# A change to a kernel

A Trainium2 kernel in raw Bass. Each change is traced through the code before it is run; then its result is given, and at the end why.

## The inputs

From the reference program:

~~~python
D_MODEL = 1024
BATCH = 1
SEQ = 256
DEPTH = 2
CHUNK = 64
Q_BLOCK = 128
LN_EPS = 1e-5
DEEPNORM_ALPHA = (2 * DEPTH) ** 0.25
DEEPNORM_BETA = (8 * DEPTH) ** -0.25
D_FF = 2816
FFN_RES = 0.5
H_A = 8
HD_A = 64
ROT_A = HD_A // 4
ROPE_THETA = 500000.0
A_W = H_A * 2 * HD_A
H_B = 16
P_B = 64
D_INNER = H_B * P_B
G_B = 2
N_B = 128
CONV_B = 4
CONV_DIM = D_INNER + 2 * G_B * N_B
H_C = 16
HD_C = 64
C_W = H_C * HD_C
N_BRANCH = 3
BR_W = 1024
_SEGMENTS = (A_W, A_W, A_W, D_INNER, CONV_DIM, H_B, C_W, C_W, C_W, N_BRANCH * D_MODEL)
SPLIT_POINTS = tuple(int(v) for v in np.cumsum(_SEGMENTS)[:-1])
N_IN = int(sum(_SEGMENTS))
DEPTH_2 = 1
D_MIX = D_MODEL
HEAD_DIM = 64
GDN_HEADS = (D_MIX // 2) // HEAD_DIM
GDN_WIDTH = GDN_HEADS * HEAD_DIM
CONV_K = 4
SWA_Q_HEADS = (D_MIX // 2) // HEAD_DIM
SWA_KV_HEADS = 2
SWA_GROUP = SWA_Q_HEADS // SWA_KV_HEADS
SWA_Q_WIDTH = SWA_Q_HEADS * HEAD_DIM
SWA_KV_WIDTH = SWA_KV_HEADS * HEAD_DIM
WINDOW = 128
BLOCK = 128
N_GROUPS = 4
def setup_inputs(seed=0):
    out = dict(first_inputs(seed))
    for name, value in second_inputs(seed + 1).items():
        if name != "x":
            out[name + "_2"] = value
    return out
def setup_inputs(seed=0):
    import zlib
    import numpy as np
    out = dict(_drawn_inputs(seed))
    spreads = {}
    factors = {'gate_bias': 8.0,
     'diff_lambda': 3.077,
     'diff_subln_g': 8.0,
     'ssm_conv_b': 7.289,
     'ssm_D': 8.0,
     'ssm_norm_g': 8.0,
     'b_ada_2': 4.749,
     'gdn_out_norm_2': 3.968,
     'q_norm_2': 8.0,
     'k_norm_2': 8.0,
     'sinks_2': 64.0,
     'b_group_2': 24.557,
     'b_router_2': 27.769}
    for name, (base, spread) in spreads.items():
        noise = np.random.default_rng([zlib.crc32(name.encode()), seed]).standard_normal(out[name].shape)
        drawn = base * np.exp(spread * noise) if base else spread * noise
        out[name] = jnp.asarray(drawn.astype(out[name].dtype))
    for name, factor in factors.items():
        out[name] = (out[name] * factor).astype(out[name].dtype)
    return out
~~~

## The kernel

This version passes the check below. Parts that the changes do not touch are left out, as marked.

~~~python
from contextlib import ExitStack
import numpy as np
import concourse.bass as bass
from concourse import mybir
F32 = mybir.dt.float32
F32R = mybir.dt.float32r
I32 = mybir.dt.int32
ACT = mybir.ActivationFunctionType
ALU = mybir.AluOpType
AX = mybir.AxisListType
P = 128
TT = 2
TOK = P * TT
# ... lines 14 to 24 left out
HA, HDA, ROT_A = 8, 64, 16
# ... lines 26 to 28 left out
HC, HDC = 16, 64
# ... lines 30 to 37 left out
W2 = dict(qkv=0, z=3 * G2W, ab=4 * G2W, sq=4 * G2W + 2 * H2, skv=5 * G2W + 2 * H2)
# ... lines 39 to 42 left out
R_XBC, R_GATES, R_QKC, R_MT, R_BRT, ROOM = 2048, 5192, 6984, 7240, 13128, 17224
R_SPARE = ROOM - D
CONSTS = {}
def shape_constants():
    p = np.arange(P)[:, None]
    j = np.arange(P)[None, :]
    parts = [
        ("ident", p == j),
# ... lines 51 to 73 left out
    at, cols = 0, []
# ... lines 75 to 81 left out
def build(nc, A, out, stop=99):
# ... lines 83 to 102 left out
    room = sb("room", [P, ROOM])
    ps = ctx.enter_context(nc.psum_tensor("ps", [P, 8, 512], F32))
    def const(name, rows=P):
        at, n = CONSTS[name]
        return consts[0:rows, at:at + n]
    ident = const("ident")
    def view(t, at, *dims):
        n = int(np.prod(dims))
        names = " ".join(f"d{i}" for i in range(len(dims)))
        return t[:, at:at + n].rearrange(f"p ({names}) -> p {names}", **{f"d{i}": d for i, d in enumerate(dims)})
# ... lines 113 to 115 left out
    brT = [over(f"brT_{part}", [P, KT, TOK], "room", R_BRT + 2048 * i) for i, part in enumerate(("hi", "lo"))]
# ... lines 117 to 123 left out
    def view_bank(b, *dims):
        names = " ".join(f"d{i}" for i in range(len(dims)))
        n = int(np.prod(dims))
        return ps[:, b, 0:n].rearrange(f"p ({names}) -> p {names}", **{f"d{i}": d for i, d in enumerate(dims)})
# ... lines 128 to 187 left out
    class ToFeatures:
# ... lines 189 to 194 left out
        def pe(self, pe, kp, bank):
            for kk in range(2):
                for t in range(TT):
                    k, at = 2 * kp + kk, kk * TOK + t * P
                    ins = pe.transpose(ps[:, bank, at:at + P], self.src[:, t, k * P:(k + 1) * P], ident)
            ins.then_inc(feat_turned, 1)
        def act(self, act, kp, bank):
            act.wait_ge(feat_turned, self.value(kp))
            nc.scalar.copy(self.dst[0][:, 2 * kp:2 * kp + 2, :], view_bank(bank, 2, TOK)).then_inc(feat_rounded, 1)
        def dve(self, dve, kp, bank):
            dve.wait_ge(feat_rounded, self.value(kp))
            k = slice(2 * kp, 2 * kp + 2)
            nc.vector.tensor_tensor(self.dst[1][:, k, :], view_bank(bank, 2, TOK), self.dst[0][:, k, :], ALU.subtract).then_inc(feat_split, 1)
# ... lines 208 to 225 left out
    class Dense:
# ... lines 227 to 251 left out
        def pe(self, pe, c, half, tiles=(0, 1)):
# ... lines 253 to 279 left out
        def source(self, part):
            b = self.banks[part]
            return ps[:, b:b + 1, 0:self.n] if self.kind == "tok" else view_bank(b, 2, TOK)
# ... lines 283 to 291 left out
    class Gated:
# ... lines 293 to 313 left out
        def down_pieces(self, u, c):
            def pieces(slot, i):
                rows = self.down_rows(u if i is None else i * 2 + u, c)
                return (raw[slot][:, 0:512], rows[:, 0:512]), (raw[slot][:, 512:], rows[:, 512:])
# ... lines 318 to 353 left out
        def pe(self, pe):
# ... lines 355 to 366 left out
            def turn_hidden(u, i):
                for t in range(TT):
                    pe.wait_ge(hid_done, self.halves(u, t, i))
                    for k in range(2):
                        ins = pe.transpose(ps[:, 6 + t, k * P:(k + 1) * P], hid[:, t, k * P:(k + 1) * P], ident)
                    ins.then_inc(hid_turned, 1)
            def down_half(ch, c, t, first):
                w = [v[:] for v in (hi[ch.hi_slot], lo[ch.slot])]
                for half in range(2):
                    cols = slice(half * 512, (half + 1) * 512)
# ... lines 377 to 477 left out
    class ModulationPieces:
# ... lines 479 to 481 left out
        rows = room[0:72, R_SPARE:R_SPARE + P]
# ... lines 483 to 485 left out
        def load_columns(self, act):
            at = 0
            for name, n in (("c_2", KT), ("b_ada_2", 6 * KT), ("norm_mix_2", KT), ("norm_ffn_2", KT)):
                act.dma_start(self.rows[at:at + n], A[name].rearrange("z (k p) -> (z k) p", p=P)).then_inc(self.rows_par, 16)
                at += n
        def turn_pe(self, pe):
            pe.wait_ge(self.rows_par, 64)
            pe.transpose(ps[:, 7, 0:72], self.rows, ident[0:72, 0:72]).then_inc(self.turned, 1)
# ... lines 494 to 498 left out
    class Gap:
# ... lines 500 to 505 left out
        def rows(self, k):
            return room[:, k * ADA_COLS:(k + 1) * ADA_COLS]
        def sp(self, sp, k):
# ... lines 509 to 511 left out
            sp.dma_start(self.rows(k), w[:, k, at:at + ADA_COLS]).then_inc(pieces.full[k % 2], 16)
        def pool(self, pool):
            for k in range(KT):
                pool.wait_ge(pieces.full[k % 2], (self.first * 4 + k // 2 + 1) * 16)
                if k == 0:
                    pool.wait_ge(pieces.turned, 2)
                    await_at_least(pool, pieces.summed, self.first)
                    nc.gpsimd.tensor_scalar(pieces.acc, self.rows(k), cols2[:, k:k + 1], None, ALU.mult).then_inc(pieces.multiplied, 1)
                else:
                    nc.gpsimd.tensor_scalar(self.rows(k), self.rows(k), cols2[:, k:k + 1], None, ALU.mult)
                    pool.drain()
                    nc.gpsimd.tensor_tensor(pieces.acc, pieces.acc, self.rows(k), ALU.add).then_inc(pieces.multiplied, 1)
# ... lines 524 to 534 left out
    class Norm:
        def __init__(self, l, nth, source, r, g, b, before, gap, turned=True):
# ... lines 537 to 548 left out
        def dve(self, dve):
# ... lines 550 to 567 left out
            dve.wait_ge(ln_squared, n)
            V.tensor_scalar(small[:, 30:31], small[:, 29:30], 1.0 / D, LN_EPS, ALU.mult, ALU.add)
            V.tensor_scalar(small[:, 31:32], mv[:, 1:2], LN_EPS, None, ALU.add).then_inc(pow_asked, 1)
            V.scalar_tensor_tensor(out=y[:, 1, :], in0=x[:, 1, :], scalar=mv[:, 0:1], in1=ln_par[:, 0, :], op0=ALU.subtract, op1=ALU.mult)
            dve.drain()
            dve.wait_ge(pow_done, self.power)
            for q in range(4):
                c = slice(q * D // 4, (q + 1) * D // 4)
                for t in range(TT):
                    ins = V.scalar_tensor_tensor(out=x[:, t, c], in0=y[:, t, c], scalar=small[:, 32 + t:33 + t], in1=ln_par[:, 1, c],
                                                 op0=ALU.mult, op1=ALU.add)
                ins.then_inc(ln_done, 1)
            if self.toT is not None:
                for kp in range(4):
                    self.toT.dve(dve, kp, kp)
            if self.gap is not None:
                self.gap.dve(dve)
        def pool(self, pool):
            pool.wait_ge(pow_asked, self.power)
            nc.gpsimd.tensor_tensor(small[:, 32:34], small[:, 30:32], const("minus_half")[:, 0:2], ALU.pow).then_inc(pow_done, 1)
        def pe(self, pe):
            if self.gap is not None:
                self.gap.pe(pe)
            if self.toT is not None:
                for kp in range(4):
                    pe.wait_ge(ln_done, self.number * 4 + kp + 1)
                    self.toT.pe(pe, kp, kp)
        def act(self, act):
            n, spare = self.number + 1, room[:, R_SPARE:R_SPARE + D]
            act.wait_ge(ln_added, n)
            nc.scalar.activation(spare, x[:, 0, :], ACT.Identity, scale=-1.0 / D, accum_out=small[:, 28:29]).then_inc(ln_mean, 1)
            act.drain()
            nc.scalar.activation(spare, x[:, 0, :], ACT.Square, bias=small[:, 28:29], accum_out=small[:, 29:30]).then_inc(ln_squared, 1)
            if self.toT is not None:
                for kp in range(4):
                    self.toT.act(act, kp, kp)
    w_mix = lambda l: layer_of(A["w_mix_in"], l)
    half_added, gate_par = sem("branch_added"), sem("gate_par")
    class Merge:
        def __init__(self, l, nth, r):
            self.l, self.nth, self.r = l, nth, r
            self.wb = A["w_branch"][l:l + 1, r].rearrange("z k n -> (z k) n")
            self.gates = merged if nth == 0 else view(room, R_GATES, TT, D)
            self.gate, self.branch = [], []
        def plan_gate(self, half):
            def bias(pe, half=half):
                pe.wait_ge(gate_par, (self.l * 3 + self.nth + 1) * 16)
                for t in range(TT):
                    pe.matmul(ps[:, self.gate[half].banks[t], :], const("ones", 1), gate_row[:, half * 512:(half + 1) * 512], start=True, stop=False)
            self.gate.append(Dense("tok", w_mix(self.l), C_G + self.r * D + half * 512, 512, xT, bias=bias, evacs=(2, 0)))
            return self.gate[-1]
        def plan_branch(self, half, gate):
            self.branch.append(Dense("tok", self.wb, half * 512, 512, brT, gate=gate, evacs=(0, 2)))
            return self.branch[-1]
        def load(self, pool):
            pool.dma_start(gate_row[:], A["gate_bias"][self.l:self.l + 1, self.r, :]).then_inc(gate_par, 16)
        def added(self, half):
            return self.l * 4 + (self.nth - 1) * 2 + half + 1
        def act(self, act, half):
            cols = slice(half * 512, (half + 1) * 512)
            b = self.gate[half]
            act.wait_ge(used, b.done)
            if self.nth == 2:
                act.wait_ge(half_added, self.added(half) - 2)
            for t in range(TT):
                nc.scalar.activation(self.gates[:, t, cols], ps[:, b.banks[t], :], ACT.Sigmoid).then_inc(evac_act, 1)
        def dve(self, dve, half):
            cols = slice(half * 512, (half + 1) * 512)
            b = self.branch[half]
            dve.wait_ge(used, b.done)
            dve.wait_ge(evac_act, self.gate[half].evac_act)
            for t in range(TT):
                nc.vector.tensor_tensor(self.gates[:, t, cols], self.gates[:, t, cols], ps[:, b.banks[t], :], ALU.mult).then_inc(evac_dve, 1)
            if self.nth:
                dve.drain()
                nc.vector.tensor_tensor(merged[:, :, cols], merged[:, :, cols], self.gates[:, :, cols], ALU.add).then_inc(half_added, 1)
    class DiffAttention:
        par, lam_sum, lam_exp = sem("a_par"), sem("a_lam_sum"), sem("a_lam_exp")
        roped, q_turned, k_turned, qT_done, kT_done = (sem(f"a_{n}") for n in ("roped", "q_turned", "k_turned", "qT", "kT"))
        scored, masked, exped, mixed = sem("a_scored"), sem("a_masked"), sem("a_exped"), sem("a_mixed")
# ... lines 648 to 654 stand in the diff
        sq = view(room, R_BRT + 3680, TT, P)
        pr = view(room, R_BRT + 3936, 2, HDA)
        w = [scratch[:, 384 * e:384 * (e + 1)] for e in range(2)]
        wT = [view(scratch, 768 + 384 * e, 3, P) for e in range(2)]
        s0, s1 = ([sm[:, a:b].rearrange("p (m k) -> p m k", m=2) for sm in (room[:, R_BRT + 2048 + 768 * e:R_BRT + 2816 + 768 * e] for e in range(2))]
                  for a, b in ((0, 256), (256, 768)))
        squares = st[:, 0:16]
        subln = vecs[:, 0:2 * HDA]
        lam4 = view(vecs, 128, 4, HDA)
        def __init__(self, l):
            self.l = l
            plan.powers += 1
            self.power = plan.powers
        def nth(self, h):
            return self.l * HA + h + 1
        def load(self, pool):
            pool.dma_start(self.subln, A["diff_subln_g"][self.l:self.l + 1, :].partition_broadcast(P)).then_inc(self.par, 16)
            pool.dma_start(vecs[:, 128:384], A["diff_lambda"].rearrange("l a d -> l (a d)")[self.l:self.l + 1, :].partition_broadcast(P)).then_inc(self.par, 16)
        def pool(self, pool):
            pool.wait_ge(pow_asked, self.power)
            nc.gpsimd.tensor_tensor(self.st[:, 32:48], self.st[:, 16:32], const("minus_half")[:, 0:16], ALU.pow).then_inc(pow_done, 1)
        def turn_heads(self, pe, h):
            if h == 0:
                pe.wait_ge(self.roped, self.l + 1)
# ... lines 679 to 688 stand in the diff
            pe.wait_ge(self.qT_done, self.nth(h))
            pe.wait_ge(self.kT_done, self.nth(h))
            await_at_least(pe, self.masked, self.nth(h - 1))
# ... lines 692 to 698 stand in the diff
            pe.wait_ge(self.mixed, self.nth(h))
            for b in range(3):
                ins = pe.transpose(ps[:, self.BANK_Q, b * P:(b + 1) * P], self.w[h % 2][:, b * P:(b + 1) * P], ident)
            ins.then_inc(self.w_turned, 1)
        def outputs(self, pe, h):
            pe.wait_ge(self.wT_done, self.nth(h))
            out, wT, v = view_bank(self.BANK_K, 2, P), self.wT[h % 2], self.qkv[:, 2, :, h * P:(h + 1) * P]
            pe.matmul(out[:, 0, :], wT[:, 0, :], v[:, 0, :], start=True, stop=True)
            pe.matmul(out[:, 1, :], wT[:, 1, :], v[:, 0, :], start=True, stop=False)
            pe.matmul(out[:, 1, :], wT[:, 2, :], v[:, 1, :], start=False, stop=True).then_inc(self.out_done, 1)
        def act_lambda(self, act):
            act.wait_ge(self.lam_sum, self.l + 1)
# ... lines 711 to 717 stand in the diff
            at = 0
            for t in range(TT):
                keys = (t + 1) * P
                for m in range(2):
                    c = 2 * t + m
                    ins = nc.scalar.activation(self.sm[e][:, at:at + keys], self.sm[e][:, at:at + keys], ACT.Exp,
                                               bias=self.hs[e][:, c:c + 1], accum_out=self.hs[e][:, 4 + c:5 + c])
                    at += keys
            ins.then_inc(self.exped, 1)
        def act_wT(self, act, h):
            act.wait_ge(self.w_turned, self.nth(h))
            nc.scalar.copy(self.wT[h % 2], view_bank(self.BANK_Q, 3, P)).then_inc(self.wT_done, 1)
        def act_out(self, act, h):
            act.wait_ge(self.out_done, self.nth(h))
            out = view_bank(self.BANK_K, TT, P)
            nc.scalar.copy(br[:, :, h * P:(h + 1) * P], out)
            for t in range(TT):
                ins = nc.scalar.activation(self.sq[:, t, :], out[:, t, :], ACT.Square, accum_out=self.squares[:, 2 * h + t:2 * h + t + 1])
            ins.then_inc(self.squared, 1)
        def dve_rope(self, dve):
            V, half = nc.vector, ROT_A // 2
            for t in range(TT):
                maps = self.qkv[:, 0:2, t, :].rearrange("p j (m d) -> p j m d", d=HDA)
                a, b = maps[:, :, :, 0:half], maps[:, :, :, half:ROT_A]
                cos, sin = (bc(const(c)[:, t * half:(t + 1) * half].unsqueeze(1).unsqueeze(1), [P, 2, 16, half]) for c in ("cos_a", "sin_a"))
                ac, bs, bcs, as_ = (view(room, R_BRT + 256 * (4 * t + i), 2, 16, half) for i in range(4))
                V.tensor_tensor(ac, a, cos, ALU.mult)
                V.tensor_tensor(bs, b, sin, ALU.mult)
                V.tensor_tensor(bcs, b, cos, ALU.mult)
                V.tensor_tensor(as_, a, sin, ALU.mult)
                dve.drain()
                V.tensor_tensor(a, ac, bs, ALU.subtract)
                V.tensor_tensor(b, bcs, as_, ALU.add)
            dve.drain()
            dve.sem_inc(self.roped, 1)
        def dve_lambda(self, dve):
            V, st, l = nc.vector, self.st, self.l
            dve.wait_ge(self.par, l * 32 + 32)
            V.tensor_tensor(self.pr, self.lam4[:, 0:4:2, :], self.lam4[:, 1:4:2, :], ALU.mult)
            dve.drain()
            V.tensor_reduce(st[:, 50:52], self.pr, AX.X, ALU.add).then_inc(self.lam_sum, 1)
            V.tensor_copy(st[:, 56:57], const("lam_init")[:, l:l + 1])
            V.tensor_copy(st[:, 57:58], const("one_minus_lam")[:, l:l + 1])
            dve.drain()
            V.tensor_scalar(self.subln, self.subln, st[:, 57:58], None, ALU.mult)
            dve.wait_ge(self.lam_exp, l + 1)
            V.tensor_tensor(st[:, 54:55], st[:, 53:54], st[:, 52:53], ALU.subtract)
            dve.drain()
            V.tensor_tensor(st[:, 55:56], st[:, 54:55], st[:, 56:57], ALU.subtract)
# ... lines 767 to 773 stand in the diff
            b0, b1 = view_bank(self.BANK_S, 2, P), view_bank(self.BANK_S + 1, 2, TOK)
            V.tensor_tensor(self.s0[e], b0, bc(mask.unsqueeze(1), [P, 2, P]), ALU.add)
            V.tensor_copy(self.s1[e][:, :, 0:P], b1[:, :, 0:P])
            V.tensor_tensor(self.s1[e][:, :, P:TOK], b1[:, :, P:TOK], bc(mask.unsqueeze(1), [P, 2, P]), ALU.add)
            dve.drain()
            V.tensor_reduce(self.hs[e][:, 0:2], self.s0[e], AX.X, ALU.max, negate=True)
            V.tensor_reduce(self.hs[e][:, 2:4], self.s1[e], AX.X, ALU.max, negate=True).then_inc(self.masked, 1)
        def dve_mix(self, dve, h):
            V, e, st = nc.vector, h % 2, self.st
            hs, w = self.hs[e], self.w[e]
            dve.wait_ge(self.exped, self.nth(h))
            V.reciprocal(hs[:, 8:12], hs[:, 4:8])
            dve.drain()
            V.tensor_scalar(hs[:, 12:16], hs[:, 8:12], st[:, 55:56], None, ALU.mult)
            V.tensor_scalar(w[:, 0:P], self.s0[e][:, 0, :], hs[:, 8:9], None, ALU.mult)
            V.tensor_scalar(w[:, P:3 * P], self.s1[e][:, 0, :], hs[:, 10:11], None, ALU.mult)
            dve.drain()
            V.scalar_tensor_tensor(out=w[:, 0:P], in0=self.s0[e][:, 1, :], scalar=hs[:, 13:14], in1=w[:, 0:P], op0=ALU.mult, op1=ALU.add)
            V.scalar_tensor_tensor(out=w[:, P:3 * P], in0=self.s1[e][:, 1, :], scalar=hs[:, 15:16], in1=w[:, P:3 * P],
                                   op0=ALU.mult, op1=ALU.add).then_inc(self.mixed, 1)
        def dve_moments(self, dve):
            dve.wait_ge(self.squared, self.nth(HA - 1))
            nc.vector.tensor_scalar(self.st[:, 16:32], self.squares, 1.0 / P, LN_EPS, ALU.mult, ALU.add).then_inc(pow_asked, 1)
        def dve_scale(self, dve):
            dve.wait_ge(pow_done, self.power)
            for h in range(HA):
                for t in range(TT):
                    head = br[:, t, h * P:(h + 1) * P]
                    ins = nc.vector.scalar_tensor_tensor(out=head, in0=head, scalar=self.st[:, 32 + 2 * h + t:33 + 2 * h + t], in1=self.subln,
                                                         op0=ALU.mult, op1=ALU.mult)
            ins.then_inc(self.ready, 1)
    class StickBreaking:
        scored, absed, logged, stay, summed, shifted, weighed, out_done, copied = (
            sem(f"c_{n}") for n in ("scored", "abs", "log", "stay", "summed", "shifted", "weighed", "out", "copied"))
        PAIRS = HC // 2
        qk = view(room, R_QKC, 16, TOK)
        v = view(room, R_QKC + 4096, TT, D)
        z, lg = ([view(t, at + 768 * j, 2, 384) for t, at in ((scratch, 0), (room, R_GATES))] for j in range(2))
        def __init__(self, l):
            self.l = l
        def nth(self, j):
            return self.l * self.PAIRS + j + 1
        def scores(self, pe, j):
            g = j % 2
            if j > 1:
                pe.wait_ge(self.copied, self.nth(j - 2))
            q, k = self.qk[:, j, :], self.qk[:, 8 + j, :]
            for e in range(2):
                rows, bank = slice(e * HDC, (e + 1) * HDC), ps[:, 2 * g + e, :]
                pe.matmul(bank[:, 0:TOK], k[rows, 0:P], q[rows], start=True, stop=True)
                ins = pe.matmul(bank[:, TOK:384], k[rows, P:TOK], q[rows, P:TOK], start=True, stop=True)
            ins.then_inc(self.scored, 1)
        def sums(self, pe, j):
            g = j % 2
            pe.wait_ge(self.stay, self.nth(j))
            for e in range(2):
                bank = ps[:, 2 * g + e, :]
                pe.matmul(bank[:, 0:384], const("from_"), self.lg[g][:, e, :], start=True, stop=False)
                ins = pe.matmul(bank[:, P:TOK], const("ones"), self.lg[g][:, e, TOK:384], start=False, stop=True)
            ins.then_inc(self.summed, 1)
        def out(self, g):
            return ps[:, 2 * g:2 * g + 2, 384:512]
        def outputs(self, pe, j):
            g = j % 2
            pe.wait_ge(self.weighed, self.nth(j))
            out = self.out(g)
            for e in range(2):
                cols = slice(e * HDC, (e + 1) * HDC)
                a, v = self.z[g][:, e, :], self.v[:, :, j * P + e * HDC:j * P + (e + 1) * HDC]
                pe.matmul(out[:, 0, cols], a[:, 0:P], v[:, 0, :], start=True, stop=True)
                pe.matmul(out[:, 1, cols], a[:, P:TOK], v[:, 0, :], start=True, stop=False)
                ins = pe.matmul(out[:, 1, cols], a[:, TOK:384], v[:, 1, :], start=False, stop=True)
            ins.then_inc(self.out_done, 1)
        def act_log(self, act, j):
            g = j % 2
            act.wait_ge(self.absed, self.nth(j))
            nc.scalar.activation(self.lg[g], self.lg[g], ACT.Exp, scale=-1.0)
            act.drain()
            nc.scalar.activation(self.lg[g], self.lg[g], ACT.Ln, bias=1.0).then_inc(self.logged, 1)
        def act_weights(self, act, j):
            g = j % 2
            act.wait_ge(self.shifted, self.nth(j))
            nc.scalar.activation(self.z[g], self.z[g], ACT.Exp).then_inc(self.weighed, 1)
        def act_out(self, act, j):
# ... lines 858 to 877 left out
    class Convolve:
# ... lines 879 to 903 left out
        def act_silu(self, act, g):
            act.wait_ge(self.added, self.n + g + 1)
            cs = slice(self.group(g)[0], self.group(g)[-1] + 1)
# ... lines 907 to 910 left out
    class Scan:
# ... lines 912 to 931 left out
        sums = view(small, 208, TT, GB, 2)
# ... lines 933 to 954 left out
        def turn_taps(self, pe, bank):
            pe.wait_ge(self.par, (self.l + 1) * 80)
            pe.transpose(ps[:, bank, 0:self.N_PAR], self.raw, ident[0:self.N_PAR, 0:self.N_PAR]).then_inc(self.cw_turned, 1)
# ... lines 958 to 962 left out
        def turn_x(self, pe, t):
            for c in range(8):
                if t == 0 and c % 4 == 0:
                    pe.wait_ge(self.convolve.done, self.convolve.n + c // 4 + 1)
                ins = pe.transpose(ps[:, 2 * t + c // 4, (c % 4) * P:(c % 4 + 1) * P], self.conv[:, c, t * P:(t + 1) * P], ident)
# ... lines 968 to 991 left out
        def outputs(self, pe, q):
# ... lines 993 to 996 left out
            for h in range(4):
                cols = slice((4 * q + h) * PB, (4 * q + h + 1) * PB)
# ... lines 999 to 1034 left out
        def dve_cum(self, dve, bank):
            V = nc.vector
            dve.wait_ge(self.cum, self.l + 1)
            V.tensor_copy(self.tab[:, 2:4, :], view_bank(bank, 3, HB)[:, 0:2, :])
            dve.drain()
            V.tensor_tensor(self.tab[:, 4, :], self.tab[:, 2, :], view_bank(bank, 3, HB)[:, 2, :], ALU.subtract).then_inc(self.cum_done, 1)
# ... lines 1041 to 1050 left out
        def dve_overlaps(self, dve):
            V = nc.vector
            dve.wait_ge(self.cb, self.l + 1)
            for g in range(GB):
                c3 = view_bank(g, 3, P)
# ... lines 1056 to 1059 left out
        def dve_exponents(self, dve, q):
# ... lines 1061 to 1063 left out
            for h in range(4):
                cols = slice(h * P, (h + 1) * P)
# ... lines 1066 to 1073 left out
        def dve_finish(self, dve, q):
            V = nc.vector
            dve.wait_ge(self.out_done, self.nth(q))
            cols = slice(q * 256, (q + 1) * 256)
            V.tensor_tensor(br[:, :, cols], view_bank(self.bank(q), TT, 256), self.xs[:, :, cols], ALU.add).then_inc(self.finished, 1)
# ... lines 1079 to 1090 left out
        def dve_scale(self, dve):
            dve.wait_ge(pow_done, self.power)
            dve.wait_ge(self.norm_par, (self.l + 1) * 16)
            for t in range(TT):
                for g in range(GB):
                    part = slice(g * D // GB, (g + 1) * D // GB)
# ... lines 1097 to 1114 left out
        def pe(self, pe, which, tiles=(0, 1)):
# ... lines 1116 to 1128 left out
    class Mixer:
        STICK = 5
        def __init__(self, l, turn_x):
# ... lines 1132 to 1136 left out
            qkv, qk_c, v_c = DiffAttention.qkv, StickBreaking.qk, StickBreaking.v
            self.proj_a = [Dense("tok", w, C_QA + c * 512, 512, xT, gate=turn_x if c == 0 else None,
                                 dst=lambda t, c=c: qkv[:, c // 2, t:t + 1, c % 2 * 512:(c % 2 + 1) * 512]) for c in range(6)]
# ... lines 1140 to 1628 left out
    class Modulation:
        done, spread = sem("mod_done"), sem("mod_spread")
        def pe(self, pe):
            pe.wait_ge(self.done, 1)
            for g in range(2):
                for k in range(KT):
                    ins = pe.matmul(ps[:, 2 * g + k // 4, (k % 4) * P:(k % 4 + 1) * P], mod[:, 2 + 3 * g, k:k + 1].to_broadcast([P, P]), ident,
# ... lines 1636 to 1649 left out
    class Modulate:
# ... lines 1651 to 1665 left out
        def dve(self, dve):
# ... lines 1667 to 1674 left out
            for q in range(4):
                c = slice(q * D // 4, (q + 1) * D // 4)
# ... lines 1677 to 1679 left out
            for kp in range(4):
                k = slice(2 * kp, 2 * kp + 2)
# ... lines 1682 to 1688 left out
        def pe(self, pe):
            for kp in range(4):
                pe.wait_ge(self.normed, self.g * 4 + kp + 1)
                for kk in range(2):
                    for t in range(TT):
                        k, at = 2 * kp + kk, kk * TOK + t * P
                        ins = pe.transpose(ps[:, kp, at:at + P], merged[:, t, k * P:(k + 1) * P], ident)
# ... lines 1696 to 1713 left out
    class Project:
        def __init__(self):
            plan.pair = 0
            plan.released = {0: (), 1: ()}
            self.blocks = [Dense("feat", w_2, W2["qkv"] + c * 512, 512, xT, dst=lambda f, c=c: xbc[:, c * 4 + f:c * 4 + 4:2, CONV - 1:]) for c in range(3)]
# ... lines 1719 to 1740 left out
    class DeltaRule:
# ... lines 1742 to 1758 left out
        kT, kbT, qT = ([view(room, 6144 + 3072 * e + 1024 * n, 8, P)[0:HD2] for e in range(2)] for n in range(3))
# ... lines 1760 to 1790 left out
        def pe(self, pe):
            n_par = CT * CONV
            pe.wait_ge(self.par, 16)
            pe.transpose(ps[:, 7, 0:n_par], self.raw, ident[0:n_par, 0:n_par]).then_inc(self.cw_turned, 1)
# ... lines 1795 to 1798 left out
            for t in range(TT):
                for c in range(CT):
                    if t == 0 and c % 4 == 0:
                        pe.wait_ge(self.convolve.done, self.convolve.n + c // 4 + 1)
                    ins = pe.transpose(ps[:, 3 * t + c // 4, (c % 4) * P:(c % 4 + 1) * P], self.conv[:, c, t * P:(t + 1) * P], ident)
# ... lines 1804 to 1806 left out
            for e in range(2):
# ... lines 1808 to 1810 left out
                for n, src in enumerate((self.k_, self.kb, self.q_)):
                    for t, h in heads:
                        pe.transpose(ps[0:HD2, 2 * n + t, h * P:(h + 1) * P], head(src, t, e, h), ident)
                for h in range(4):
                    ins = pe.transpose(ps[0:HD2, 6, h * P:(h + 1) * P], head(self.qg, 1, e, h), ident)
                ins.then_inc(self.split, 1)
            for e in range(2):
# ... lines 1818 to 1820 left out
                for t, h in heads:
                    s, cols = 4 * t + h, slice(h * P, (h + 1) * P)
                    pe.matmul(ps[:, t, cols], self.tab[:, 0, t, 4 * e + h:4 * e + h + 1].to_broadcast([P, P]), const("upto"), start=True, stop=True)
                    pe.matmul(ps[:, 2 + t, cols], self.kT[e][:, s, :], self.kbT[e][:, s, :], start=True, stop=True)
                    ins = pe.matmul(ps[:, 4 + t, cols], self.kT[e][:, s, :], self.qT[e][:, s, :], start=True, stop=True)
# ... lines 1826 to 1833 left out
            def update(e, both):
                for t, h in heads:
                    s, cols = 4 * t + h, slice(h * P, (h + 1) * P)
# ... lines 1837 to 1840 left out
            for e in range(2):
                pe.wait_ge(self.level, e + 1)
                l_times_t(e, lambda s: ident)
# ... lines 1844 to 1858 left out
            cols = lambda h: slice(h * HD2, (h + 1) * HD2)
# ... lines 1860 to 1887 left out
        def act(self, act):
# ... lines 1889 to 1909 left out
            for e in range(2):
                act.wait_ge(self.split, e + 1)
                nc.scalar.copy(self.kT[e], ps[0:HD2, 0:2, :].rearrange("p a (h n) -> p (a h) n", n=P))
                nc.scalar.copy(self.qgT[e], view_bank(6, 4, P)[0:HD2]).then_inc(self.splitT, 1)
# ... lines 1914 to 1917 left out
            with act.Fori(0, LEVELS - 1) as v:
                for e in range(2):
                    act.wait_ge(self.lt, v * 2 + (e + 3))
                    nc.scalar.copy(self.LT[e][:, 0:4, :], view_bank(4 * e, 4, P)).then_inc(self.lt0_done, 1)
            for e in range(2):
                act.wait_ge(self.u0, e + 1)
                nc.scalar.copy(self.wT[e], view_bank(4 * e + 1, 4, P)[0:HD2]).then_inc(self.wT_done, 1)
            for e in range(2):
                act.wait_ge(self.out_done, e + 1)
                nc.scalar.copy(br[:, :, 256 * e:256 * (e + 1)], view_bank(4 * e, TT, 256))
            act.drain()
            act.sem_inc(self.copied, 1)
        def dve(self, dve):
# ... lines 1931 to 1946 left out
            G = view_bank(6, 2, TT, H2)
# ... lines 1948 to 1976 left out
            for e in range(2):
                dve.wait_ge(self.split, e + 1)
                V.tensor_copy(self.kbT[e], big(2)[0:HD2])
                V.tensor_copy(self.qT[e], big(4)[0:HD2]).then_inc(self.splitT, 1)
# ... lines 1981 to 1996 left out
            eye = bc(ident.unsqueeze(1), [P, 8, P])
            def copy_lt(e):
                V.tensor_copy(self.LT[e][:, 4:8, :], view_bank(4 * e + 1, 4, P)).then_inc(self.lt1_done, 1)
# ... lines 2000 to 2055 left out
    class WindowAttention:
        roped, angles_done, trig_done = sem("s_roped"), sem("s_angles"), sem("s_trig")
        turned, qT_done, kT_done, scored, masked, exped = (sem(f"s_{n}") for n in ("turned", "qT", "kT", "scored", "masked", "exped"))
# ... lines 2059 to 2067 left out
        qT = [view(room, 8192 + 1280 * g, H2 // KV2, TOK)[0:HD2] for g in range(2)]
        kT = [room[0:HD2, 8192 + 1280 * g + 1024:8192 + 1280 * (g + 1)] for g in range(2)]
        bank = (5, 0)
        ss, rs_ = small[:, 0:20], small[:, 20:40]
        nmx, sums, esink, inv = ([view(small, 48 + 8 * (2 * i + g), TT, H2 // KV2) for g in range(2)] for i in range(4))
# ... lines 2073 to 2077 left out
        def pe(self, pe):
            pe.wait_ge(self.roped, 1)
            carry(pe)
            for g in range(KV2):
                for h in range(self.GQ):
                    for t in range(TT):
                        at = (h % 2) * TOK + t * P
                        pe.transpose(ps[0:HD2, 2 * g + h // 2, at:at + P], self.qk[:, t, g * self.GQ + h, :], ident)
                for t in range(TT):
                    ins = pe.transpose(ps[0:HD2, 4 + g, t * P:(t + 1) * P], self.qk[:, t, H2 + g, :], ident)
                ins.then_inc(self.turned, 1)
            for g in range(KV2):
                b = self.bank[g]
                pe.wait_ge(self.qT_done, g + 1)
                pe.wait_ge(self.kT_done, KV2)
                for h in range(self.GQ):
                    pe.matmul(ps[:, b, h * P:(h + 1) * P], self.qT[g][:, h, 0:P], self.kT[g][:, 0:P], start=True, stop=True)
                    ins = pe.matmul(ps[:, b + 1 + h // 2, (h % 2) * TOK:(h % 2 + 1) * TOK], self.qT[g][:, h, P:TOK], self.kT[g], start=True, stop=True)
                ins.then_inc(self.scored, 1)
            for g in range(KV2):
                b = self.bank[g]
                pe.wait_ge(self.weighed, g + 1)
                for h in range(self.GQ):
                    pe.transpose(ps[:, b, h * P:(h + 1) * P], self.s0[g][:, h, :], ident)
                    for n in range(2):
                        ins = pe.transpose(ps[:, b + 1 + n, h * P:(h + 1) * P], self.s1[g][:, h, n * P:(n + 1) * P], ident)
# ... lines 2104 to 2119 left out
        def act(self, act):
            for g in range(KV2):
                act.wait_ge(self.turned, g + 1)
                nc.scalar.mul(self.qT[g], ps[0:HD2, 2 * g:2 * g + 2, :].rearrange("p a (h n) -> p (a h) n", n=TOK), HD2 ** -0.5).then_inc(self.qT_done, 1)
# ... lines 2124 to 2132 left out
            for g in range(KV2):
                act.wait_ge(self.out_done, g + 1)
                nc.scalar.copy(br[:, :, G2W + 256 * g:G2W + 256 * (g + 1)], view_bank(3 + g, TT, 256))
# ... lines 2136 to 2167 left out
        def dve(self, dve):
# ... lines 2169 to 2202 left out
            for g in range(KV2):
                dve.wait_ge(self.turned, g + 1)
                V.tensor_copy(self.kT[g], ps[0:HD2, 4 + g, 0:TOK]).then_inc(self.kT_done, 1)
            for g in range(KV2):
# ... lines 2207 to 2209 left out
                V.tensor_tensor(s0, view_bank(self.bank[g], self.GQ, P), causal, ALU.add)
# ... lines 2211 to 2236 left out
    class Router:
# ... lines 2238 to 2269 left out
        def dve(self, dve):
            V = nc.vector
            dve.wait_ge(self.logits_done, 1)
            V.tensor_tensor(self.lg, view_bank(4, TT, ROUTE), bc(router_b.unsqueeze(1), [P, TT, ROUTE]), ALU.add)
# ... lines 2274 to 2354 left out
    def _(sp):
        sp.dma_start(ident, A["shape_constants"][:, 0:P]).then_inc(in_par, 16)
# ... lines 2357 to 2444 left out
~~~

## The check

Each version is built for the chip and then run in the instruction-level simulator with its race detector on. The run must end, and the outputs must be finite and agree with the reference within bounds. A version can fail by a data race, a semaphore race, a deadlock, NaN or inf, wrong values, a read of memory that it has not written, or a refusal by the build. The simulator fills memory that was never written with NaN and refuses most reads of bytes that still belong to an earlier tile.

## Change 1, to the kernel above

~~~diff
--- before.py
+++ after.py
@@ -648,7 +648,7 @@
         w_turned, wT_done, out_done, squared, ready = (sem(f"a_{n}") for n in ("w_turned", "wT", "out", "squared", "ready"))
         BANK_Q, BANK_K, BANK_S = 0, 1, 2
         qkv = view(room, 0, 3, TT, D)
-        qT, kT = ([view(room, R_BRT + 1024 * e + 512 * j, 2, TOK)[0:HDA] for e in range(2)] for j in range(2))
+        qT, kT = ([room[:, R_BRT + 512 * e + 256 * j:R_BRT + 512 * e + 256 * (j + 1)] for e in range(2)] for j in range(2))
         sm = [room[:, R_BRT + 2048 + 768 * e:R_BRT + 2816 + 768 * e] for e in range(2)]
         st = room[:, R_BRT + 3584:R_BRT + 3648]
         hs = [room[:, R_BRT + 3648 + 16 * e:R_BRT + 3664 + 16 * e] for e in range(2)]
@@ -679,10 +679,8 @@
             else:
                 pe.wait_ge(self.squared, self.nth(h - 2))
             for j, s in enumerate((self.q_turned, self.k_turned)):
-                for m in range(2):
-                    for t in range(TT):
-                        ins = pe.transpose(ps[0:HDA, j, m * TOK + t * P:m * TOK + (t + 1) * P],
-                                           self.qkv[:, j, t, h * P + m * HDA:h * P + (m + 1) * HDA], ident)
+                for t in range(TT):
+                    ins = pe.transpose(ps[:, j, t * P:(t + 1) * P], self.qkv[:, j, t, h * P:(h + 1) * P], ident)
                 ins.then_inc(s, 1)
         def scores(self, pe, h):
             e = h % 2
@@ -692,7 +690,8 @@
             for t in range(TT):
                 keys = (t + 1) * P
                 for m in range(2):
-                    ins = pe.matmul(ps[:, self.BANK_S + t, m * keys:(m + 1) * keys], self.qT[e][:, m, t * P:(t + 1) * P], self.kT[e][:, m, 0:keys],
+                    rows = slice(m * HDA, (m + 1) * HDA)
+                    ins = pe.matmul(ps[:, self.BANK_S + t, m * keys:(m + 1) * keys], self.qT[e][rows, t * P:(t + 1) * P], self.kT[e][rows, 0:keys],
                                     start=True, stop=True)
             ins.then_inc(self.scored, 1)
         def turn_weights(self, pe, h):
@@ -711,7 +710,7 @@
             nc.scalar.activation(self.st[:, 52:54], self.st[:, 50:52], ACT.Exp).then_inc(self.lam_exp, 1)
         def act_qT(self, act, h):
             act.wait_ge(self.q_turned, self.nth(h))
-            nc.scalar.mul(self.qT[h % 2], view_bank(self.BANK_Q, 2, TOK)[0:HDA], HDA ** -0.5).then_inc(self.qT_done, 1)
+            nc.scalar.mul(self.qT[h % 2], ps[:, self.BANK_Q, 0:TOK], HDA ** -0.5).then_inc(self.qT_done, 1)
         def act_exp(self, act, h):
             e = h % 2
             act.wait_ge(self.masked, self.nth(h))
@@ -767,7 +766,7 @@
             dve.drain()
         def dve_kT(self, dve, h):
             dve.wait_ge(self.k_turned, self.nth(h))
-            nc.vector.tensor_copy(self.kT[h % 2], view_bank(self.BANK_K, 2, TOK)[0:HDA]).then_inc(self.kT_done, 1)
+            nc.vector.tensor_copy(self.kT[h % 2], ps[:, self.BANK_K, 0:TOK]).then_inc(self.kT_done, 1)
         def dve_mask(self, dve, h):
             V, e, mask = nc.vector, h % 2, const("chunk_add")
             dve.wait_ge(self.scored, self.nth(h))
~~~

### Trace

1. The diff, hunk by hunk.
 - Hunk 1: `qT`, `kT` go from 512 columns on 64 partitions to 256 columns on 128 partitions, at `R_BRT + 512 * e + 256 * j` in `room`.
 - Hunk 2: `turn_heads` makes one 128x128 transpose per `t` into `ps[:, j, t * P:(t + 1) * P]`, banks 0 and 1; `q_turned`, `k_turned` still incremented.
 - Hunk 3: `scores` picks a map by `rows = slice(m * HDA, (m + 1) * HDA)` of both operands; output in banks 2 and 3 unchanged.
 - Hunk 4: `act_qT` reads `ps[:, self.BANK_Q, 0:TOK]`.
 - Hunk 5: `dve_kT` reads `ps[:, self.BANK_K, 0:TOK]`.

2. Addresses of hunk 1. With j=0 for qT and j=1 for kT, relative to `R_BRT`: qT[0] is 0..255, kT[0] 256..511, qT[1] 512..767, kT[1] 768..1023. The four are disjoint. `sm` begins at 2048, so nothing collides above. The old layout ran to 2047, so the new one lies inside it in columns. Partitions 64..127 are new in this use.

3. Who else uses partitions 64..127 of those columns? `dve_rope` puts `ac, bs, bcs, as_` at `R_BRT + 256 * (4 * t + i)`, which is 0..2047 on all partitions. Those are read by the last `V.tensor_tensor(a, ...)` and `(b, ...)`, then `dve.drain()` and `dve.sem_inc(self.roped, 1)`. At h=0 PE waits `self.roped` at l + 1 before transposing, and `act_qT` writes only after `q_turned`. The chain rope, roped, q_turned, write orders the new partitions as it does the old ones. `brT_hi` sits on the same columns too, but the rope scratch already overwrites it on all 128 partitions before this point, so no new exposure arises.

4. Contents of the transposes. The source `self.qkv[:, j, t, h * P:(h + 1) * P]` is 128 tokens by 128 features, map 0 in features 0..63 and map 1 in 64..127. After transposing, partition m*64+d holds feature d of map m, column t*128+i holds token i of tile t. First trip h=0, j=0: t=0 fills bank 0 columns 0..127, t=1 columns 128..255. j=1 does the same in bank 1. A middle head, h=3, reads features 384..511; the last, h=7, reads 896..1023, inside D=1024. Operand and `ident` are both 128 partitions and fp32, hence legal. `ins` is the t=1 transpose, so its increment follows t=0, matmuls completing in program order.

5. The copies. Bank 0 columns 0..255 on 128 partitions are all written by the two transposes, and `act_qT` reads exactly those, shape [128, 256], into qT of shape [128, 256]. `dve_kT` matches in bank 1. ACT and DVE read different banks. No NaN bytes are read: old columns 256..511 of these banks are no longer touched by the copies. The counts stay one increment per head for `q_turned`, `k_turned`, `qT_done`, `kT_done`, equal to `nth(h)`.

6. Slot reuse: can head 2 overwrite qT[0] while head 0's scores still read it? `act_qT` for h=2 waits `q_turned` of head 2. Its `turn_heads` waits `self.squared` at nth(0), and head 0's squares come after its outputs, which come after its weights were mixed from its scores. So the score matmuls of head 0 have ended. The same chain serves h=7 against h=5.

7. `scores`, values. For m=0, lhsT is partitions 0..63 of qT, rhs partitions 0..63 of kT; for m=1 both are 64..127. Contraction is 64 deep with equal start partitions, each sum covering one map's 64 dimensions. Output shapes: t=0, keys=128, columns 0..127 and 128..255 of bank 2. t=1, keys=256, columns 0..255 and 256..511 of bank 3. `dve_mask` views these as (2, P) and (2, TOK), unchanged. Arithmetically the scores are right, and start partition 64 is a legal row position. `start=True` on each clears bits only, and no sum is split, so accumulation state is harmless.

8. `scores`, where the operands sit in the array. The row tile of a matmul follows the start partition of its operands. m=0 now uses rows 0..63, tile row 0; m=1 uses rows 64..127, tile row 64. Before the change both maps began at partition 0, so consecutive matmuls shared one row tile. Is it permitted that m=0 and m=1 write one bank? The Trainium skill (PSUM) says different row tiles must not access one PSUM bank at the same time, that software has to keep them apart, and that two TensorE writes from different row tiles of one tiling mode into one bank and quadrant raise `PSUM_COLLISION` from 4 fp32 columns up.

9. Trip t=0: matmul m=0 streams 128 columns from row tile 0 to `ps[:, 2, 0:128]`. The next PE instruction, m=1, streams 128 columns from row tile 64 to `ps[:, 2, 128:256]`. Both outputs span partitions 0..127, all four quadrants, in bank 2. Disjoint columns do not help, since the rule goes by bank and quadrant. Trip t=1: the same pair in bank 3, 256 columns each. Heads 1..7 repeat it.

10. Does anything separate the pair? Between m=0 and m=1 there is no wait, drain or semaphore; the sole increment is `ins.then_inc(self.scored, 1)` after the last matmul. Queue order alone is in question: the Trainium skill (TensorE, packing small matmuls) states that matmuls in distinct row groups run concurrently, starting about 4 ns apart, although they start and end in program order. Streaming 128 columns takes far longer than that, so their writes overlap. The order of completion gives no protection against simultaneous access.

11. Comparison with `StickBreaking.scores`, which also slices `rows` at e*64. There `bank = ps[:, 2 * g + e, :]`: row tile 0 writes bank 2g and row tile 64 writes bank 2g+1, never one bank for both. The two matmuls that do share a bank have the same `rows`. The new `scores` lacks that separation.

12. Remaining neighbours. Across the t boundary, m=1 of t=0 (bank 2) and m=0 of t=1 (bank 3) use different banks. The full-height transposes ahead write banks 0 and 1. The waits on `qT_done`, `kT_done` and `masked` remain, so DVE's reads of banks 2 and 3 for the previous head are ordered before the new writes.

13. Weighing. Layout, contents, counts and reuse all hold, and the values would be right if the matmuls ran one by one. The fault met first is in layer 0, head 0, t=0: two row tiles writing bank 2 with nothing between them, present on every schedule. It is expected to be reported as a PSUM bank conflict. The remaining doubt is whether the simulator's detector treats two matmuls of the same queue this way.

Verdict before the run: it fails with a data race (chance of passing: 22 in 100).

### Result

The version failed with a data race.

~~~text
PsumBankConflict: PSUM bank conflict (core 0): PE WRITE(ps) and the earlier PE WRITE(ps) both use PSUM bank 2, partitions 0-31, and nothing orders them: the earlier instruction is PE instruction #1174 and engine PE is only synchronized with PE instructions through #1161. PSUM collision: two Tensor Engine matmuls from different row tiles (stationary operands at SBUF partitions 0 and 64, tiling mode 64x128) write the same PSUM bank quadrant (partitions 0-127 and 0-127) without ordering. The PE array runs different row tiles of one tiling mode concurrently; on trn2 this is NRT error 1004 (PSUM_COLLISION) at 4 or more fp32 columns per matmul and silently wrong sums at 1-2 columns.
Prior Instruction I-2854 :  PE Matmult wait:S[a_kT]>=1 out=[dt.float32@ps_set+1024:[[4096, 128], [1, 128]]] in=[dt.float32@room_set+13384:[[17224, 64], [1, 128]], dt.float32@room_set+13128:[[17224, 64], [1, 128]]] start_tensor_calc=True stop_tensor_calc=True tile_size=(64, 128) tile_position=(0, 0) 
Current Instruction I-2855 :  PE Matmult out=[dt.float32@ps_set+1152:[[4096, 128], [1, 128]]] in=[dt.float32@room_set+1115720:[[17224, 64], [1, 128]], dt.float32@room_set+1115464:[[17224, 64], [1, 128]]] start_tensor_calc=True stop_tensor_calc=True tile_size=(64, 128) tile_position=(64, 0) 
~~~

## Trying a fix

Steps 8 to 10 found it: I-2854 and I-2855 are `m=0` and `m=1` at `t=0`, from row tiles 0 and 64, writing `ps` offsets 1024 and 1152, both in bank 2. The repair gives each map its own bank; 128 + 256 = 384 columns fit.

~~~diff
--- before.py
+++ after.py
@@ -692,5 +692,5 @@
                 for m in range(2):
                     rows = slice(m * HDA, (m + 1) * HDA)
-                    ins = pe.matmul(ps[:, self.BANK_S + t, m * keys:(m + 1) * keys], self.qT[e][rows, t * P:(t + 1) * P], self.kT[e][rows, 0:keys],
+                    ins = pe.matmul(ps[:, self.BANK_S + m, t * P:t * P + keys], self.qT[e][rows, t * P:(t + 1) * P], self.kT[e][rows, 0:keys],
                                     start=True, stop=True)
             ins.then_inc(self.scored, 1)
@@ -771,5 +771,5 @@
             V, e, mask = nc.vector, h % 2, const("chunk_add")
             dve.wait_ge(self.scored, self.nth(h))
-            b0, b1 = view_bank(self.BANK_S, 2, P), view_bank(self.BANK_S + 1, 2, TOK)
+            b0, b1 = ps[:, self.BANK_S:self.BANK_S + 2, 0:P], ps[:, self.BANK_S:self.BANK_S + 2, P:P + TOK]
             V.tensor_tensor(self.s0[e], b0, bc(mask.unsqueeze(1), [P, 2, P]), ALU.add)
             V.tensor_copy(self.s1[e][:, :, 0:P], b1[:, :, 0:P])
~~~

Bank 2 now takes only row tile 0 and bank 3 only row tile 64, as in `StickBreaking.scores`. `dve_mask` reads the same [128, 2, 128] and [128, 2, 256] shapes across the two banks, so `s0` and `s1` keep their layout. No count changes, and `scored` and `masked` still guard both banks. The remaining risk is an ordering between these banks and PE writes in left-out code, which seems small. Chance of passing: 90 in 100.

The patched version passed the check.

The run confirms that the bank split with the new views in `dve_mask` passes the check; the patched version was not run on a chip. The patch cures the fault: it adds no wait and keeps the whole change. The hunks were not tested apart. "Bank 2 now takes only row tile 0" holds within `scores`: `StickBreaking.sums` also writes banks 2 and 3, from all 128 rows. The printed code shows no other place to mend.

## Why change 1 failed

The Trainium skill (PSUM) gives the rule: different row tiles of one tiling mode must not write one bank and quadrant at the same time, and software has to keep them apart. The old code was protected because both maps lay on partitions 0..63, one row tile.

A chip would be harmed too. The skill reports error 1004 as measured at 4 or more fp32 columns, and these matmuls write 128 and 256.

The trace in hindsight. The forecast was right. Steps 8 to 10 decided it, and they hold. Step 9 named the pair that the message prints. Step 11 found the separation that the patched version adopts, one bank for each row slice. The result settles the doubt of step 13: the checker does report two matmuls of one queue. The operand layout, copies and reuse closed in steps 2 to 6 are kept by the patched version; of step 7 it keeps the operands and changes where the scores land in banks 2 and 3. The pair at t=1 in bank 3 had the same fault, with 256 columns for each matmul, but was not reached, since the first conflict ended the run.

To carry over. When a change moves matmul operands to another start partition so that matmuls fall in different row tiles of one tiling mode, check that no two of them write one PSUM bank and quadrant without an order between them; disjoint columns and queue order do not suffice.
